# A change to a kernel

A Trainium2 kernel in raw Bass. Each change is traced through the code before it is run; then its result is given, and at the end why.

## The inputs

From the reference program:

~~~python
D_MODEL = 1024
BATCH = 1
SEQ = 512
DEPTH = 2
N_CONV_LAYERS = DEPTH // 2
N_ATTN_LAYERS = DEPTH - N_CONV_LAYERS
CONV_WIDTH = 31
HEAD_DIM = 64
N_Q_HEADS = D_MODEL // HEAD_DIM
N_KV_HEADS = 4
GQA_GROUP = N_Q_HEADS // N_KV_HEADS
WINDOW = 128
ROPE_THETA = 10000.0
N_EXPERTS = 16
N_GROUPS = 4
EXPERTS_PER_GROUP = N_EXPERTS // N_GROUPS
TOP_K = 2
D_EXPERT = D_MODEL // 2
EXPERT_BLOCK = 256
LN_EPS = 1e-5
NEG_INF = -1e30
DEEPNORM_ALPHA = (2.0 * DEPTH) ** 0.25
DEEPNORM_BETA = (8.0 * DEPTH) ** -0.25
kernel_name = "yoco_conformer_swa_sink_grouped_moe"
_drawn_inputs = setup_inputs
def setup_inputs(seed: int = 0) -> dict:
    key = jax.random.key(seed)
    ks = iter(jax.random.split(key, 32))
    f32 = jnp.float32
    def nrm(shape, scale):
        return jax.random.normal(next(ks), shape, f32) * scale
    D, E, F = D_MODEL, N_EXPERTS, D_EXPERT
    nA, nB = N_CONV_LAYERS, N_ATTN_LAYERS
    kvd = N_KV_HEADS * HEAD_DIM
    inp = {}
    inp['x'] = jax.random.normal(next(ks), (BATCH, SEQ, D), f32)
    inp['positions'] = jnp.broadcast_to(jnp.arange(SEQ, dtype=jnp.int32), (BATCH, SEQ))
    inp['conv_w1'] = nrm((nA, D, 2 * D), D ** -0.5)
    inp['conv_b1'] = nrm((nA, 2 * D), 0.02)
    inp['conv_dw'] = nrm((nA, CONV_WIDTH, D), CONV_WIDTH ** -0.5)
    inp['conv_dwb'] = nrm((nA, D), 0.02)
    inp['conv_ln_g'] = 1.0 + nrm((nA, D), 0.02)
    inp['conv_ln_b'] = nrm((nA, D), 0.02)
    inp['conv_w2'] = nrm((nA, D, D), D ** -0.5 * DEEPNORM_BETA)
    inp['conv_b2'] = nrm((nA, D), 0.02)
    inp['kv_w'] = jnp.concatenate([nrm((D, kvd), D ** -0.5),
                                   nrm((D, kvd), D ** -0.5 * DEEPNORM_BETA)], axis=1)
    inp['kv_b'] = nrm((2 * kvd,), 0.02)
    inp['attn_wq'] = nrm((nB, D, N_Q_HEADS * HEAD_DIM), D ** -0.5)
    inp['attn_bq'] = nrm((nB, N_Q_HEADS * HEAD_DIM), 0.02)
    inp['attn_sinks'] = nrm((nB, N_Q_HEADS), 1.0)
    inp['attn_wo'] = nrm((nB, N_Q_HEADS * HEAD_DIM, D), D ** -0.5 * DEEPNORM_BETA)
    inp['attn_bo'] = nrm((nB, D), 0.02)
    inp['router_w'] = nrm((D, E), D ** -0.5)
    inp['router_b'] = nrm((E,), 0.01)
    inp['moe_w_gate'] = nrm((DEPTH, E, D, F), D ** -0.5)
    inp['moe_w_up'] = nrm((DEPTH, E, D, F), D ** -0.5)
    inp['moe_w_down'] = nrm((DEPTH, E, F, D), F ** -0.5 * DEEPNORM_BETA)
    inp['ln_g'] = 1.0 + nrm((DEPTH, 2, D), 0.02)
    inp['ln_b'] = nrm((DEPTH, 2, D), 0.02)
    return inp
def setup_inputs(seed=0):
    import zlib
    import numpy as np
    out = dict(_drawn_inputs(seed))
    spreads = {}
    factors = {'conv_b1': 3.088,
     'conv_ln_g': 2.805,
     'conv_ln_b': 4.327,
     'kv_b': 3.937,
     'attn_bq': 44.364,
     'attn_sinks': 8.0}
    for name, (base, spread) in spreads.items():
        noise = np.random.default_rng([zlib.crc32(name.encode()), seed]).standard_normal(out[name].shape)
        drawn = base * np.exp(spread * noise) if base else spread * noise
        out[name] = __import__('jax').numpy.asarray(drawn.astype(out[name].dtype))
    for name, factor in factors.items():
        out[name] = (out[name] * factor).astype(out[name].dtype)
    return out
~~~

## The kernel

This version passes the check below. Parts that the changes do not touch are left out, as marked.

~~~python
import math
from contextlib import ExitStack
import concourse.bass as bass
from concourse import mybir
F32 = mybir.dt.float32
BF16 = mybir.dt.bfloat16
I32 = mybir.dt.int32
U32 = mybir.dt.uint32
ALU = mybir.AluOpType
ACT = mybir.ActivationFunctionType
AX = mybir.AxisListType
P = 128
D = 1024
S = 512
T = S // P
KD = D // P
CW = 31
HD = 64
HH = HD // 2
# ... lines 20 to 23 left out
E = 16
NG = 4
EPG = E // NG
F = D // 2
DEPTH = 2
CAP = 64
NBLK = S // CAP
TBLK = 2 * E
# ... lines 32 to 35 left out
NEG = -1e30
# ... lines 37 to 40 left out
def two_pi_parts():
    parts, rest = [], TWO_PI
    for bits in (6, 15, 24):
        part = math.floor(rest * 2.0 ** bits) / 2.0 ** bits
# ... lines 45 to 48 left out
def trunk(nc, x_in, positions, conv_w1, conv_b1, conv_dw, conv_dwb, conv_ln_g, conv_ln_b,
          conv_w2, conv_b2, kv_w, kv_b, attn_wq, attn_bq, attn_sinks, attn_wo, attn_bo,
          router_w, router_b, moe_w_gate, moe_w_up, moe_w_down, ln_g, ln_b, out):
# ... lines 52 to 58 stand in the diff
        def sb(name, shape, dt=F32):
            return ctx.enter_context(nc.sbuf_tensor(name, shape, dt))
        def sem(name):
            return ctx.enter_context(nc.semaphore(name))
# ... lines 63 to 71 left out
        ident = sb("ident", [P, P])
        upper = sb("upper", [P, P], BF16)
        ones = sb("ones", [P, P], BF16)
        mask = sb("mask", [P, 2 * P])
        rbrow = sb("rbrow", [P, E])
# ... lines 77 to 83 left out
        tokid = sb("tokid", [P, T], U32)
# ... lines 85 to 113 stand in the diff
        mxs = sb("mxs", [P, NQ])
# ... lines 115 to 119 left out
        def view(at, *shape):
            n = math.prod(shape)
            v = arena[:, at:at + n]
            if len(shape) == 2:
                v = v.rearrange("p (a b) -> p a b", a=shape[0])
            if len(shape) == 3:
                v = v.rearrange("p (a b c) -> p a b c", a=shape[0], b=shape[1])
            return v
# ... lines 128 to 152 left out
        sg = [view(4608 + i * 256, 256) for i in range(3)]
        hh = [view(5376 + i * 256, 256) for i in range(3)]
# ... lines 155 to 164 stand in the diff
        s_rows = sem("s_rows")
# ... lines 166 to 170 left out
        s_dc = sem("s_dc")
        s_tokinit = sem("s_tokinit")
# ... lines 173 to 187 left out
        s_xa = sem("s_xa")
# ... lines 189 to 194 left out
        s_C = sem("s_C")
        s_cadd = sem("s_cadd")
        s_ln = sem("s_ln")
        s_xst = sem("s_xst")
# ... lines 199 to 208 stand in the diff
        s_tokr = sem("s_tokr")
        s_tokf = sem("s_tokf")
        s_tokt = sem("s_tokt")
        s_tokT = sem("s_tokT")
# ... lines 213 to 215 left out
        s_idx = sem("s_idx")
# ... lines 217 to 242 left out
        s_yg = [sem(f"s_yg{i}") for i in range(2)]
# ... lines 244 to 251 left out
        bank_read = [sem(f"bank_read{i}") for i in range(3)]
# ... lines 253 to 274 left out
        gate_src = moe_w_gate.rearrange("l e (p k) f -> p (l e) (k f)", k=KD)
# ... lines 276 to 286 stand in the diff
            bank, n = place[u]
            if n > 1:
                pe.wait_ge(bank_read[bank - 5], n - 1)
        def full(eng, u):
            bank, n = place[u]
            eng.wait_ge(bank_full[bank - 5], n)
            return bank
        def taken(eng, u):
            bank, n = place[u]
            eng.wait_ge(bank_read[bank - 5], n)
# ... lines 297 to 312 left out
        def _(sp):
# ... lines 314 to 336 left out
            sp.wait_ge(s_g1, 2)
            gate(0, 0, 0)
            sp.wait_ge(s_g1, 4)
            up(0, 0, 0)
            sp.wait_ge(s_pec, 1)
            down(0, 0, 0)
            sp.wait_ge(s_pec, 2)
            gate(0, 1, 1)
            sp.wait_ge(s_C, T)
            up(0, 1, 1)
            down(0, 1, 1)
# ... lines 348 to 353 stand in the diff
            sp.wait_ge(s_gud, E)
            sp.dma_start(slot(3, KD), wo_src[:, :, 0:512]).then_inc(s_wo[0], 16)
            sp.dma_start(slot(4, KD), wo_src[:, :, 512:1024]).then_inc(s_wo[1], 16)
            sp.wait_ge(s_dn, E)
# ... lines 358 to 368 left out
        def _(pe):
# ... lines 370 to 421 left out
            def stage_c(t):
# ... lines 423 to 426 left out
                if t >= 1:
                    pe.wait_ge(s_cadd, t)
                for h in range(2):
                    for c in range(KD):
                        last = pe.matmul(ps[:, 4 + h, :], hc[t % 2][:, c, :],
                                         slot(4 + c // 4, 4)[:, c % 4, h * 512:(h + 1) * 512],
# ... lines 433 to 447 stand in the diff
            stage_b(0)
# ... lines 449 to 454 stand in the diff
                    stage_a(t + 2)
# ... lines 456 to 473 stand in the diff
                last.then_inc(signal, 1)
            def half_products(bank, act, w, signal, first=None):
# ... lines 476 to 489 left out
            def experts(l):
# ... lines 491 to 573 left out
# ... lines 574 to 580 stand in the diff
                free(pe, u)
                bank = place[u][0]
                if kind in ("Xa", "Da"):
                    pe.wait_ge(s_ln, (T if kind == "Xa" else 2 * T) + t + 1)
# ... lines 585 to 602 left out
                elif kind in ("QTa", "QTb"):
                    h = "ab".index(kind[2])
                    pe.wait_ge(s_qr, 2 * t + h + 1)
                    for j in range(4):
                        i = 8 * h + 2 * j
                        last = pe.transpose(ps[:, bank, j * P:(j + 1) * P],
                                            qr[:, i:i + 2, :].rearrange("p a b -> p (a b)"), ident[:, :])
                elif kind in ("W0", "W1"):
# ... lines 611 to 613 left out
# ... lines 614 to 619 stand in the diff
                    for k in range(KD):
                        last = pe.matmul(ps[:, bank, 0:E], xTt[:, k, :], rw[:, k, :],
                                         start=(k == 0), stop=(k == KD - 1))
                last.then_inc(bank_full[bank - 5], 1)
# ... lines 624 to 663 left out
            for t in range(T):
# ... lines 665 to 675 left out
# ... lines 676 to 682 stand in the diff
# ... lines 683 to 685 left out
            def own(ins):
                done[0] += 1
                ins.then_inc(s_dc, 1)
                dve.wait_ge(s_dc, done[0])
# ... lines 690 to 737 left out
            def norm_conv(t, n):
                dve.wait_ge(s_At, t + 1)
                moments(lambda h: ps[:, h, :], n, s_mv)
                dve.wait_ge(s_rs, n + 1)
                dve.wait_ge(s_mv, n + 1)
                if t >= 2:
                    dve.wait_ge(s_Bt, t - 1)
                dve.tensor_scalar(ntok[t % 2], ps[:, 0:2, :].rearrange("p a b -> p (a b)"), mv[:, n, 0:1],
                                  rstd[:, n:n + 1], ALU.subtract, ALU.mult).then_inc(s_nt, 1)
            def norm_x(t, n, l, which):
                xt = x_sb[:, t, :]
                moments(lambda h: x_sb[:, t, h * 512:(h + 1) * 512], n, s_mv)
                dve.wait_ge(s_mv, n + 1)
                own(dve.scalar_tensor_tensor(out=xt, in0=xt, scalar=mv[:, n, 0:1], in1=lnrow[:, which, 0, :],
                                             op0=ALU.subtract, op1=ALU.mult))
                dve.wait_ge(s_rs, n + 1)
                dve.scalar_tensor_tensor(out=xt, in0=xt, scalar=rstd[:, n:n + 1], in1=lnrow[:, which, 1, :],
                                         op0=ALU.mult, op1=ALU.add).then_inc(s_ln, 1)
            def add_product(t, bank, signal, count):
                for h in range(2):
                    ins = dve.tensor_tensor(x_sb[:, t, h * 512:(h + 1) * 512], x_sb[:, t, h * 512:(h + 1) * 512],
# ... lines 759 to 791 stand in the diff
                dve.tensor_tensor(gs[:, 2, :], c, d, ALU.max)
                own(dve.tensor_tensor(gs[:, 3, :], c, d, ALU.min))
                dve.tensor_tensor(gs[:, 4, :], gs[:, 0, :], gs[:, 2, :], ALU.max)
                dve.tensor_tensor(gs[:, 1, :], gs[:, 1, :], gs[:, 3, :], ALU.max)
# ... lines 796 to 832 stand in the diff
                own(dve.tensor_reduce(more, cmp7[:, :, :], AX.X, ALU.add))
                dve.tensor_copy(extra[:, l, :], more[0:1, :]).then_inc(s_extra, 1)
                own(dve.tensor_tensor(extras_before[:, :, :], before[:, :, :],
                                      more.unsqueeze(1).to_broadcast([P, E, E]), ALU.mult))
                own(dve.tensor_reduce(first, extras_before[:, :, :], AX.X, ALU.add))
# ... lines 838 to 857 stand in the diff
# ... lines 858 to 861 left out
                def gated(e, b, later):
# ... lines 863 to 866 left out
                    dve.tensor_tensor(hh[b], sg[b], ps[:, 2, 0:256], ALU.mult).then_inc(s_h, 1)
# ... lines 868 to 906 left out
            def combine(l, n):
                for t in range(T):
                    b = t % 2
                    dve.wait_ge(s_yg[b], 32 * (2 * l + t // 2 + 1))
                    y0, y1 = yg[b]
                    own(dve.tensor_scalar(y0, y0, gate_w[:, 0, t:t + 1], None, ALU.mult))
                    own(dve.scalar_tensor_tensor(out=y0, in0=y1, scalar=gate_w[:, 1, t:t + 1], in1=y0,
                                                 op0=ALU.mult, op1=ALU.add))
                    dve.scalar_tensor_tensor(out=x_sb[:, t, :], in0=x_sb[:, t, :], scalar=ALPHA, in1=y0,
# ... lines 916 to 922 stand in the diff
            dve.wait_ge(s_ropeT, 1)
            dve.wait_ge(s_rows1, 16 * 5)
            def rotate(t, src, heads, dst, tmp):
# ... lines 926 to 933 left out
                dve.tensor_tensor(ta, hi, cs, ALU.mult)
                own(dve.tensor_tensor(tb, lo, sn, ALU.mult))
# ... lines 936 to 941 stand in the diff
                if kind == "KV":
# ... lines 943 to 945 left out
                    dve.tensor_tensor(k_sb, ps[:, bank, 0:KVD], kvrow[:, 0:KVD], ALU.add
                                      ).then_inc(bank_read[bank - 5], 1)
# ... lines 948 to 951 left out
                elif kind in ("Q0", "Q1"):
# ... lines 953 to 955 left out
                    dve.tensor_tensor(q_sb, ps[:, bank, :], bqrow[:, h * 512:(h + 1) * 512], ALU.add
                                      ).then_inc(bank_read[bank - 5], 1)
                    taken(dve, u)
                    part = qr[:, 8 * h:8 * h + 8, :]
                    rotate(t, q_sb.rearrange("p (h d) -> p h d", h=8), 8,
                           (part[:, :, 0:HH], part[:, :, HH:HD]), tq).then_inc(s_qr, 1)
                elif kind in ("W0", "W1"):
# ... lines 963 to 965 left out
                    dve.tensor_tensor(half_x, half_x, ps[:, bank, :], ALU.add).then_inc(bank_read[bank - 5], 1)
                    if h == 1:
                        taken(dve, ("W0", t))
# ... lines 969 to 975 stand in the diff
# ... lines 976 to 979 left out
                sv = pr[m % 2][:, :, lo:256]
                dve.scalar_tensor_tensor(out=sv, in0=sc, scalar=1.0 / math.sqrt(HD),
                                         in1=mask[:, lo:256].unsqueeze(1).to_broadcast([P, GQ, 256 - lo]),
                                         op0=ALU.mult, op1=ALU.add).then_inc(s_ss, 1)
# ... lines 984 to 1011 left out
# ... lines 1012 to 1018 stand in the diff
        @block.scalar
        def _(act):
            g = ctx.enter_context(act.register("act_extra"))
            act.reg_mov(g, 1)
            nth = ctx.enter_context(act.register("act_nth"))
# ... lines 1024 to 1065 left out
            def silu_conv(t):
                act.wait_ge(s_Bt, t + 1)
                if t >= 2:
                    act.wait_ge(s_C, t - 1)
                for c in range(KD):
                    ins = act.activation(hc[t % 2][:, c, :], ps[:, 2 + c // 4, (c % 4) * P:(c % 4 + 1) * P], ACT.Silu,
                                         bias=prmT[:, PBET + c:PBET + c + 1], scale=prmT[:, PGAM + c:PGAM + c + 1])
                ins.then_inc(s_hc, 1)
            def normed(t):
                act.wait_ge(s_ln, t + 1)
                act.dma_start(xd_rows[:, t, :], x_sb[:, t, :]).then_inc(s_xst, 16)
# ... lines 1077 to 1082 stand in the diff
                    silu_conv(t + 1)
# ... lines 1084 to 1087 left out
            norm_rows(1, 0, s_rows1)
# ... lines 1089 to 1100 stand in the diff
                    act.wait_ge(s_gate, e + (M0 + 1))
# ... lines 1102 to 1143 left out
                with act.Fori(0, (E - 4) // 2) as i:
# ... lines 1145 to 1147 left out
                    silu(2 * i + 5, 1, True)
# ... lines 1149 to 1155 stand in the diff
                into = {"Xa": xTt[:, 0:4, :], "Xb": xTt[:, 4:8, :], "Da": xTt[:, 0:4, :], "Db": xTt[:, 4:8, :],
                        "KT": kT[:, :, t * P:(t + 1) * P], "QTa": qT[t % 2][:, 0:4, :],
                        "QTb": qT[t % 2][:, 4:8, :]}.get(kind)
# ... lines 1159 to 1164 stand in the diff
                                   ).then_inc(bank_read[bank - 5], 1)
# ... lines 1166 to 1205 left out
                keep_o(t, NKV - 1)
# ... lines 1207 to 1213 stand in the diff
                act.dma_start(out_rows[:, t, :], x_sb[:, t, :]).then_inc(s_out, 16)
            act.wait_ge(s_out, 16 * T)
        @block.gpsimd
        def _(pool):
# ... lines 1218 to 1223 left out
            def own(ins):
                done[0] += 1
                ins.then_inc(s_pc, 1)
                pool.wait_ge(s_pc, done[0])
            own(pool.memset(ident[:, :], 0.0))
            pool.affine_select(out=ident[:, :], in_=ident[:, :], compare_op=ALU.not_equal, fill=1.0, base=0,
                               pattern=[[-1, P]], channel_multiplier=1).then_inc(s_pool0, 1)
            pool.memset(half[:, :], -0.5)
            pool.memset(cv[:, KD - 1, :], 0.0)
# ... lines 1233 to 1240 stand in the diff
            own(pool.memset(before[:, :, :], 1.0))
            pool.affine_select(out=before[:, :, :], in_=before[:, :, :], compare_op=ALU.is_gt, fill=0.0, base=0,
                               pattern=[[1, E], [-1, E]], channel_multiplier=0)
            own(pool.memset(mask[:, :], 0.0))
            pool.affine_select(out=mask[:, 0:P], in_=mask[:, 0:P], compare_op=ALU.is_gt, fill=NEG, base=0,
                               pattern=[[1, P]], channel_multiplier=-1)
            pool.affine_select(out=mask[:, P:2 * P], in_=mask[:, P:2 * P], compare_op=ALU.is_ge, fill=NEG, base=0,
                               pattern=[[-1, P]], channel_multiplier=1)
            pool.iota(tokid[:, :], pattern=[[P, T]], base=0, channel_multiplier=1)
            exact = {"allow_small_or_imprecise_dtypes": True}
# ... lines 1251 to 1256 stand in the diff
            own(ins)
            pool.wait_ge(s_x0T, T)
            pool.wait_ge(s_rows, 16 * 8)
            for t in range(T):
                own(pool.tensor_scalar(x_sb[:, t, :], x_sb[:, t, :], ALPHA, None, ALU.mult))
                pool.tensor_tensor(x_sb[:, t, :], x_sb[:, t, :], resrow, ALU.add).then_inc(s_xa, 1)
            pool.wait_ge(s_prC, 1)
            for c in range(DVE_TILES, KD):
                pool.wait_ge(s_g1, c if c < KD - 1 else KD)
                pool.affine_select(out=diag(c), in_=dwT[:, c, 0:CW].unsqueeze(2).to_broadcast([P, CW, P]),
                                   compare_op=ALU.is_equal, fill=0.0, base=0, pattern=[[0, CW], [-1, P]],
                                   channel_multiplier=1).then_inc(s_diag, 1)
# ... lines 1269 to 1279 left out
            pool.tensor_scalar(tmp, ang, 0.5, math.pi / 2, ALU.mult, ALU.add).then_inc(s_rope, 1)
            pool.wait_ge(s_sin, 1)
            sv, cv_ = rope_w[:, 1, :], rope_w[:, 3, :]
# ... lines 1283 to 1286 left out
            pool.tensor_scalar(cflat, cflat, -2.0, 1.0, ALU.mult, ALU.add).then_inc(s_ropeT, 1)
            def inverse_std(n):
# ... lines 1289 to 1307 stand in the diff
                                        in_offset=bass.IndirectOffsetOnAxis(ap=idx[:, idx_col:idx_col + 1], axis=0)
                                        ).then_inc(signal, 16)
            def experts(l):
                M0 = E * l
# ... lines 1312 to 1318 stand in the diff
                    gather_x(xg[b], b, s_xg[b])
# ... lines 1320 to 1328 stand in the diff
                            pool.wait_ge(s_oidx, now)
# ... lines 1330 to 1339 stand in the diff
                    extras(2 * i + 1)
# ... lines 1341 to 1343 left out
            def combine(l, n):
                stored = in_register(pool, r_pool, pool.snap(g, min_val=1, max_val=4096) * 32)
# ... lines 1346 to 1351 stand in the diff
                    for j in range(2):
                        pool.indirect_dma_start(out=yg[t % 2][j], out_offset=None, in_=y_dram[:, :],
                                                in_offset=bass.IndirectOffsetOnAxis(ap=rowi[:, j, t:t + 1], axis=0)
                                                ).then_inc(s_yg[t % 2], 16)
                gather_y(0)
                gather_y(1)
                for t in range(T):
# ... lines 1359 to 1365 stand in the diff
            for t in range(T):
                full(pool, ("Xa", t))
                full(pool, ("Xb", t))
# ... lines 1369 to 1375 stand in the diff
        'conv_w2', 'conv_b2', 'kv_w', 'kv_b', 'attn_wq', 'attn_bq', 'attn_sinks', 'attn_wo', 'attn_bo',
# ... lines 1377 to 1389 left out
    for i, (shape, dtype) in enumerate(_OUTS):
# ... lines 1391 to 1396 left out
~~~

## The check

Each version is built for the chip and then run in the instruction-level simulator with its race detector on. The run must end, and the outputs must be finite and agree with the reference within bounds. A version can fail by a data race, a semaphore race, a deadlock, NaN or inf, wrong values, a read of memory that it has not written, or a refusal by the build. The simulator fills memory that was never written with NaN and refuses most reads of bytes that still belong to an earlier tile. The race detector takes semaphore waits and drains, with what follows from them, as order. Queue order serves between TensorE's matmuls and transposes, except in the row-tile case below; on another engine it does not order a compute instruction's write after an earlier compute instruction's read, whatever the distance. It also counts as data races, when nothing orders them, two engines on one PSUM bank and 32-partition quadrant, reads included; two matmuls from different row tiles of one tiling mode into one bank and quadrant; and two Pool instructions in which different Q7 cores both read or both write the same 16 partitions, the cores being counted from each operand's start partition. A wait on an engine's compute instruction covers its earlier compute instructions. Most reads of SBUF or PSUM bytes last written under another tensor's name are refused, padding included.

## Change 1, to the kernel above

~~~diff
--- before.py
+++ after.py
@@ -52,7 +52,7 @@
     x_rows = x_in.rearrange("a (t p) d -> p (a t) d", p=P)
     out_rows = out.rearrange("a (t p) d -> p (a t) d", p=P)
     x_dram = nc.dram_tensor("x_dram", [S, D], F32).ap()
-    tok_dram = nc.dram_tensor("tok_dram", [TBLK * CAP, 1], U32).ap()
+    tok_dram = nc.dram_tensor("tok_dram", [E * S, 1], U32).ap()
     y_dram = nc.dram_tensor("y_dram", [TBLK * CAP, D], F32).ap()
     xd_rows = x_dram.rearrange("(t p) d -> p t d", p=P)
     with ExitStack() as ctx:
@@ -85,29 +85,34 @@
         ramp4 = sb("ramp4", [P, NG])
         ramp16 = sb("ramp16", [P, E])
         ebase = sb("ebase", [P, E])
+        tbase = sb("tbase", [P, E])
         thr = sb("thr", [P, NBLK - 1])
-        zidx = sb("zidx", [P, TBLK * CAP // P], U32)
         half = sb("half", [P, 1])
         mv = sb("mv", [P, NLN, 2])
         vareps = sb("vareps", [P, NLN])
         rstd = sb("rstd", [P, NLN])
         bns = sb("bns", [P, 2, 6])
-        lgs = sb("lgs", [P, T, E])
+        rankf = sb("rankf", [P, T, E])
         aff = sb("aff", [P, T, E])
-        gsm = sb("gsm", [P, 4, T])
-        onehot = [sb(f"onehot{j}", [P, T, E]) for j in range(2)]
+        sel, seln, r1 = (sb(name, [P, E]) for name in ("sel", "seln", "r1"))
+        r2, r3 = (sb(name, [P, 2, E]) for name in ("r2", "r3"))
+        gs = sb("gs", [P, 5, NG])
+        gsm = sb("gsm", [P, 2])
+        onehot = sb("onehot", [P, 2, T, E])
         gatev = sb("gatev", [P, 2, T])
         gsum = sb("gsum", [P, T])
         gate_w = sb("gate_w", [P, 2, T])
         mask_b = sb("mask_b", [P, T, E], BF16)
         rowf = sb("rowf", [P, 2, T])
         rowi = sb("rowi", [P, 2, T], U32)
+        placef = sb("placef", [P, 2])
+        place_i = sb("place_i", [P, 2, T], U32)
         cntf = sb("cntf", [P, 4, E])
         before = sb("before", [P, E, E])
         extra = sb("extra", [1, DEPTH, E], I32)
-        tok_r = sb("tok_r", [TBLK, CAP], U32)
-        tok_f = sb("tok_f", [TBLK, CAP])
-        tokT = sb("tokT", [CAP, TBLK], U32)
+        tok_r = sb("tok_r", [E * NBLK, CAP], U32)
+        tok_f = sb("tok_f", [E * NBLK, CAP])
+        tokT = sb("tokT", [CAP, E * NBLK], U32)
         idx = sb("idx", [CAP, 3], U32)
         exs = sb("exs", [P, 2, NQ])
         negm = sb("negm", [P, NQ])
@@ -155,10 +160,10 @@
         hT = [view(6144 + i * 256, 2, P) for i in range(3)]
         ysb = [view(6912 + i * S, S) for i in range(3)]
         yg = [[view(8448 + (2 * i + j) * D, D) for j in range(2)] for i in range(2)]
-        selv, seln, r1, r2 = (view(8448 + i * T * E, T, E) for i in range(4))
-        gs = view(8448 + 4 * T * E, 5, T * NG)
-        cmp7 = view(8448 + 6 * T * E, E, NBLK - 1)
-        extras_before = view(8448 + 8 * T * E, E, E)
+        rows_t = view(8448, T, E)
+        rows_j = view(8448 + T * E, 2 * T, E)
+        cmp7 = view(8448 + 3 * T * E, E, NBLK - 1)
+        extras_before = view(8448 + 5 * T * E, E, E)
         ps = ctx.enter_context(nc.psum_tensor("ps", [P, 8, 512], F32))
         s_x = [sem(f"s_x{t}") for t in range(T)]
         s_small = sem("s_small")
@@ -199,10 +204,11 @@
         s_Dt = sem("s_Dt")
         s_xTt = sem("s_xTt")
         s_lg = sem("s_lg")
-        s_lgc = sem("s_lgc")
         s_aff = sem("s_aff")
         s_mask = sem("s_mask")
         s_rank = sem("s_rank")
+        s_rankc = sem("s_rankc")
+        s_place = sem("s_place")
         s_rowi = sem("s_rowi")
         s_extra = sem("s_extra")
         s_scat = sem("s_scat")
@@ -276,11 +282,13 @@
         up_src = moe_w_up.rearrange("l e (p k) f -> p (l e) (k f)", k=KD)
         down_src = moe_w_down.rearrange("l e (j p) n -> p (l e) j n", p=P)
         def fillers(t):
-            plan = [("Xa Xb", "KV"), ("Q0", "W0"), ("Q1", "KT W1"), ("QTa Da Db", "QTb E")]
-            return [tuple([(u, t + 1 if u[0] in "XKQ" else t - 1) for u in part.split()
-                           if (t + 1 < T if u[0] in "XKQ" else t >= 1)] for part in pair) for pair in plan]
+            plan = [("Xa Xb", "KV R"), ("Q0", "W0"), ("Q1", "KT W1"), ("QTa Da Db", "QTb E")]
+            units = [[[(u, t + (1 if u[0] in "XKQ" else -2 if u == "R" else -1)) for u in part.split()]
+                      for part in pair] for pair in plan]
+            return [tuple([(u, n) for u, n in part if 0 <= n < T] for part in pair) for pair in units]
         first_units = [(u, 0) for u in "Xa Xb KV Q0 Q1 KT QTa QTb".split()]
-        last_units = [(u, T - 1) for u in "W0 W1 Da Db E".split()]
+        last_units = [("W0", T - 1), ("W1", T - 1), ("R", T - 2), ("Da", T - 1), ("Db", T - 1), ("E", T - 1),
+                      ("R", T - 1)]
         order = first_units + [u for t in range(T) for pair in fillers(t) for part in pair for u in part] + last_units
         place = {u: (5 + i % 3, i // 3 + 1) for i, u in enumerate(order)}
         def free(pe, u):
@@ -348,6 +356,8 @@
             experts_from_2(0)
             sp.wait_ge(s_gud, E - 1)
             sp.dma_start(slot(0, KD), kv_src).then_inc(s_wkv, 16)
+            for b in range(2):
+                sp.wait_ge(s_yg[b], 32 * 2)
             sp.dma_start(slot(1, KD), wq_src[:, :, 0:512]).then_inc(s_wq[0], 16)
             sp.wait_ge(s_dn, E - 1)
             sp.dma_start(slot(2, KD), wq_src[:, :, 512:1024]).then_inc(s_wq[1], 16)
@@ -433,15 +443,30 @@
                                          start=(c == 0), stop=(c == KD - 1))
                 last.then_inc(s_C, 1)
             def stage_d(t):
-                n = t
                 pe.wait_ge(s_ln, t + 1)
-                if n >= 1:
-                    pe.wait_ge(s_lgc, n)
+                if t >= 1:
+                    pe.wait_ge(s_aff, t)
+                if t >= 2:
+                    pe.wait_ge(s_rankc, t - 1)
                 transposes(6, lambda j: x_sb[:, t, j::KD], s_Dt)
-                pe.wait_ge(s_xTt, n + 1)
+                pe.wait_ge(s_xTt, t + 1)
                 for k in range(KD):
                     last = pe.matmul(ps[:, 6, 0:E], xTt[:, k, :], rw[:, k, :], start=(k == 0), stop=(k == KD - 1))
                 last.then_inc(s_lg, 1)
+            def rank_products(l, t, bank):
+                pe.wait_ge(s_mask, T * l + t + 1)
+                for u in range(t + 1):
+                    last = pe.matmul(ps[:, bank, 0:E], (upper if u == t else ones)[:, :], mask_b[:, u, :],
+                                     start=(u == 0), stop=(u == t))
+                if t == T - 1:
+                    for u in range(T):
+                        last = pe.matmul(ps[:, bank, E:2 * E], ones[:, :], mask_b[:, u, :],
+                                         start=(u == 0), stop=(u == T - 1))
+                return last
+            def stage_r(t):
+                if t >= 1:
+                    pe.wait_ge(s_rankc, t)
+                rank_products(0, t, 7).then_inc(s_rank, 1)
             pe.wait_ge(s_pecv, KD - DVE_TILES)
             pe.wait_ge(s_tap, (CW + 1) * DVE_TILES)
             stage_a(0)
@@ -449,6 +474,8 @@
             stage_a(1)
             for t in range(T):
                 stage_c(t)
+                if t >= 2:
+                    stage_r(t - 2)
                 if t + 1 < T:
                     stage_b(t + 1)
                 if t + 2 < T:
@@ -456,18 +483,11 @@
                 if t >= 1:
                     stage_d(t - 1)
             stage_d(T - 1)
-            def ranks(l):
-                pe.wait_ge(s_mask, l + 1)
-                for t in range(T):
-                    for u in range(t + 1):
-                        pe.matmul(ps[:, 0, t * E:(t + 1) * E], (upper if u == t else ones)[:, :], mask_b[:, u, :],
-                                  start=(u == 0), stop=(u == t))
-                for u in range(T):
-                    last = pe.matmul(ps[:, 0, T * E:(T + 1) * E], ones[:, :], mask_b[:, u, :],
-                                     start=(u == 0), stop=(u == T - 1))
-                last.then_inc(s_rank, 1)
+            stage_r(T - 2)
+            stage_r(T - 1)
+            def token_table(l):
                 pe.wait_ge(s_tokf, l + 1)
-                pe.transpose(ps[0:CAP, 1, 0:TBLK], tok_f[:, :], ident[0:TBLK, 0:TBLK]).then_inc(s_tokt, 1)
+                pe.transpose(ps[0:CAP, 1, 0:E * NBLK], tok_f[:, :], ident[:, :]).then_inc(s_tokt, 1)
             def gathered_T(src, signal):
                 for j in range(KD):
                     last = pe.transpose(ps[:, 0, j * CAP:(j + 1) * CAP], src[0:CAP, j::KD], ident[0:CAP, 0:CAP])
@@ -574,7 +594,7 @@
                 step(E - 1, E // 2 - 1, 1, last=True)
                 stage_h(E - 1, 1, last=True)
                 stage_y(E - 1, E // 2 - 1, 1)
-            ranks(0)
+            token_table(0)
             experts(0)
             def unit(u):
                 kind, t = u
@@ -614,6 +634,8 @@
                     for k in range(KD):
                         last = pe.matmul(ps[:, bank, :], oT[t % 2][:, k, :], slot(3 + h, KD)[:, k, :],
                                          start=(k == 0), stop=(k == KD - 1))
+                elif kind == "R":
+                    last = rank_products(1, t, bank)
                 else:
                     taken(pe, ("Da", t))
                     taken(pe, ("Db", t))
@@ -676,7 +698,7 @@
                 values(t, NKV - 1)
             for u in last_units:
                 unit(u)
-            ranks(1)
+            token_table(1)
             experts(1)
         @block.vector
         def _(dve):
@@ -759,33 +781,14 @@
                                             ps[:, bank + h, :], ALU.add)
                 ins.then_inc(signal, 1)
                 dve.wait_ge(signal, count)
-            def keep_logits(t):
-                dve.wait_ge(s_lg, t + 1)
-                dve.tensor_copy(lgs[:, t, :], ps[:, 6, 0:E]).then_inc(s_lgc, 1)
-            dve.wait_ge(s_rows, 16 * 8)
-            n = 0
-            norm_conv(0, n)
-            n += 1
-            norm_conv(1, n)
-            n += 1
-            for t in range(T):
-                dve.wait_ge(s_C, t + 1)
-                dve.wait_ge(s_xa, t + 1)
-                add_product(t, 4, s_cadd, t + 1)
-                norm_x(t, n, 0, 0)
-                n += 1
-                if t + 2 < T:
-                    norm_conv(t + 2, n)
-                    n += 1
-                if t >= 1:
-                    keep_logits(t - 1)
-            keep_logits(T - 1)
-            def route(l):
-                dve.wait_ge(s_aff, l + 1)
-                tg = "p t (g e) -> p (t g) e"
-                own(dve.tensor_tensor(selv[:, :, :], aff[:, :, :], rbrow[:, :].unsqueeze(1).to_broadcast([P, T, E]),
-                                      ALU.add))
-                v = selv[:, :, :].rearrange(tg, g=NG)
+            def route(l, t):
+                if l == 0:
+                    dve.wait_ge(s_aff, t + 1)
+                else:
+                    taken(dve, ("E", t))
+                at = aff[:, t, :]
+                own(dve.tensor_tensor(sel[:, :], at, rbrow[:, :], ALU.add))
+                v = sel[:, :].rearrange("p (g e) -> p g e", g=NG)
                 a, b, c, d = (v[:, :, i] for i in range(EPG))
                 dve.tensor_tensor(gs[:, 0, :], a, b, ALU.max)
                 dve.tensor_tensor(gs[:, 1, :], a, b, ALU.min)
@@ -796,37 +799,44 @@
                 own(dve.tensor_tensor(gs[:, 0, :], gs[:, 0, :], gs[:, 2, :], ALU.min))
                 own(dve.tensor_tensor(gs[:, 1, :], gs[:, 1, :], gs[:, 0, :], ALU.max))
                 own(dve.tensor_tensor(gs[:, 4, :], gs[:, 4, :], gs[:, 1, :], ALU.add))
-                def first_of_max(score, width, ramp, out, tmp):
-                    shape = [P, T, width]
-                    rampb = ramp[:, :].unsqueeze(1).to_broadcast(shape)
-                    own(dve.tensor_reduce(gsm[:, 0, :], score, AX.X, ALU.max))
-                    own(dve.tensor_tensor(tmp, score, gsm[:, 0, :].unsqueeze(2).to_broadcast(shape), ALU.is_equal))
-                    own(dve.tensor_tensor(tmp, tmp, rampb, ALU.mult))
-                    own(dve.tensor_reduce(gsm[:, 1, :], tmp, AX.X, ALU.min))
-                    own(dve.tensor_tensor(out, rampb, gsm[:, 1, :].unsqueeze(2).to_broadcast(shape), ALU.is_equal))
-                def tgv(i):
-                    return gs[:, i, :].rearrange("p (t g) -> p t g", g=NG)
-                first_of_max(tgv(4), NG, ramp4, tgv(0), tgv(1))
-                own(dve.tensor_scalar(gs[:, 1, :], gs[:, 0, :], -NEG, NEG, ALU.mult, ALU.add))
-                full = [P, T * NG, EPG]
-                sv = seln[:, :, :].rearrange(tg, g=NG)
+                def first_of_max(score, ramp, out, tmp):
+                    own(dve.tensor_reduce(gsm[:, 0:1], score, AX.X, ALU.max))
+                    own(dve.scalar_tensor_tensor(out=tmp, in0=score, scalar=gsm[:, 0:1], in1=ramp[:, :],
+                                                 op0=ALU.is_equal, op1=ALU.mult))
+                    own(dve.tensor_reduce(gsm[:, 1:2], tmp, AX.X, ALU.min))
+                    own(dve.tensor_scalar(out, ramp[:, :], gsm[:, 1:2], None, ALU.is_equal))
+                first_of_max(gs[:, 4, :], ramp4, gs[:, 0, :], gs[:, 1, :])
+                dve.tensor_scalar(gs[:, 1, :], gs[:, 0, :], -NEG, NEG, ALU.mult, ALU.add)
+                full = [P, NG, EPG]
+                sv = seln[:, :].rearrange("p (g e) -> p g e", g=NG)
                 own(dve.tensor_tensor(sv, v, gs[:, 0, :].unsqueeze(2).to_broadcast(full), ALU.mult))
                 own(dve.tensor_tensor(sv, sv, gs[:, 1, :].unsqueeze(2).to_broadcast(full), ALU.add))
-                for j in range(2):
-                    first_of_max(seln[:, :, :], E, ramp16, onehot[j][:, :, :], r1[:, :, :])
-                    own(dve.tensor_tensor(r2[:, :, :], aff[:, :, :], onehot[j][:, :, :], ALU.mult))
-                    own(dve.tensor_reduce(gatev[:, j, :], r2[:, :, :], AX.X, ALU.add))
-                    if j == 0:
-                        own(dve.scalar_tensor_tensor(out=seln[:, :, :], in0=onehot[0][:, :, :], scalar=-3e38,
-                                                     in1=seln[:, :, :], op0=ALU.mult, op1=ALU.add))
-                dve.tensor_tensor(mask_b[:, :, :], onehot[0][:, :, :], onehot[1][:, :, :], ALU.add).then_inc(s_mask, 1)
-                own(dve.tensor_tensor(gsum[:, :], gatev[:, 0, :], gatev[:, 1, :], ALU.add))
-                own(dve.reciprocal(gsum[:, :], gsum[:, :]))
-                own(dve.tensor_tensor(gate_w[:, :, :], gatev[:, :, :],
-                                      gsum[:, :].unsqueeze(1).to_broadcast([P, 2, T]), ALU.mult))
-                dve.wait_ge(s_rank, l + 1)
+                first_of_max(seln[:, :], ramp16, onehot[:, 0, t, :], r1[:, :])
+                own(dve.scalar_tensor_tensor(out=seln[:, :], in0=onehot[:, 0, t, :], scalar=-3e38, in1=seln[:, :],
+                                             op0=ALU.mult, op1=ALU.add))
+                first_of_max(seln[:, :], ramp16, onehot[:, 1, t, :], r1[:, :])
+                dve.tensor_tensor(mask_b[:, t, :], onehot[:, 0, t, :], onehot[:, 1, t, :], ALU.add).then_inc(s_mask, 1)
+                own(dve.tensor_tensor(r3[:, :, :], onehot[:, :, t, :], at.unsqueeze(1).to_broadcast([P, 2, E]),
+                                      ALU.mult))
+                own(dve.tensor_reduce(gatev[:, :, t], r3[:, :, :], AX.X, ALU.add))
+            def places(l, t, bank):
+                if l == 0:
+                    dve.wait_ge(s_rank, t + 1)
+                own(dve.tensor_tensor(r1[:, :], ps[:, bank, 0:E], tbase[:, :], ALU.add))
+                own(dve.tensor_tensor(r2[:, :, :], onehot[:, :, t, :], r1[:, :].unsqueeze(1).to_broadcast([P, 2, E]),
+                                      ALU.mult))
+                own(dve.tensor_reduce(placef[:, :], r2[:, :, :], AX.X, ALU.add))
+                dve.tensor_copy(place_i[:, :, t], placef[:, :]).then_inc(s_place, 1)
+                if t == T - 1:
+                    dve.tensor_copy(cntf[:, 0, :], ps[:, bank, E:2 * E])
+                kept = dve.tensor_copy(rankf[:, t, :], ps[:, bank, 0:E])
+                kept.then_inc(s_rankc if l == 0 else bank_read[bank - 5], 1)
+                if l == 0:
+                    dve.wait_ge(s_rankc, t + 1)
+                else:
+                    taken(dve, ("R", t))
+            def table(l):
                 count, more, first, shift = (cntf[:, i, :] for i in range(4))
-                own(dve.tensor_copy(count, ps[:, 0, T * E:(T + 1) * E]))
                 shape = [P, E, NBLK - 1]
                 own(dve.tensor_tensor(cmp7[:, :, :], count.unsqueeze(2).to_broadcast(shape),
                                       thr[:, :].unsqueeze(1).to_broadcast(shape), ALU.is_gt))
@@ -838,20 +848,48 @@
                 own(dve.scalar_tensor_tensor(out=shift, in0=first, scalar=float(CAP), in1=ebase[:, :],
                                              op0=ALU.mult, op1=ALU.subtract))
                 own(dve.tensor_scalar(shift, shift, float(CAP * (E - 1)), None, ALU.add))
-                rank = ps[:, 0, 0:T * E].rearrange("p (t e) -> p t e", e=E)
                 wide = [P, T, E]
-                own(dve.tensor_scalar(r1[:, :, :], rank, float(CAP), None, ALU.is_ge))
-                own(dve.tensor_tensor(r1[:, :, :], r1[:, :, :], shift.unsqueeze(1).to_broadcast(wide), ALU.mult))
-                own(dve.tensor_tensor(r1[:, :, :], r1[:, :, :], rank, ALU.add))
-                own(dve.tensor_tensor(r1[:, :, :], r1[:, :, :], ebase[:, :].unsqueeze(1).to_broadcast(wide), ALU.add))
+                own(dve.tensor_scalar(rows_t[:, :, :], rankf[:, :, :], float(CAP), None, ALU.is_ge))
+                own(dve.tensor_tensor(rows_t[:, :, :], rows_t[:, :, :], shift.unsqueeze(1).to_broadcast(wide), ALU.mult))
+                own(dve.tensor_tensor(rows_t[:, :, :], rows_t[:, :, :], rankf[:, :, :], ALU.add))
+                own(dve.tensor_tensor(rows_t[:, :, :], rows_t[:, :, :], ebase[:, :].unsqueeze(1).to_broadcast(wide),
+                                      ALU.add))
                 for j in range(2):
-                    own(dve.tensor_tensor(r2[:, :, :], r1[:, :, :], onehot[j][:, :, :], ALU.mult))
-                    own(dve.tensor_reduce(rowf[:, j, :], r2[:, :, :], AX.X, ALU.add))
+                    ins = dve.tensor_tensor(rows_j[:, j * T:(j + 1) * T, :], rows_t[:, :, :], onehot[:, j, :, :], ALU.mult)
+                own(ins)
+                dve.tensor_tensor(gsum[:, :], gatev[:, 0, :], gatev[:, 1, :], ALU.add)
+                own(dve.tensor_reduce(rowf[:, :, :].rearrange("p j t -> p (j t)"), rows_j[:, :, :], AX.X, ALU.add))
                 dve.tensor_copy(rowi[:, :, :], rowf[:, :, :]).then_inc(s_rowi, 1)
+                own(dve.reciprocal(gsum[:, :], gsum[:, :]))
+                dve.tensor_tensor(gate_w[:, :, :], gatev[:, :, :], gsum[:, :].unsqueeze(1).to_broadcast([P, 2, T]),
+                                  ALU.mult)
                 dve.wait_ge(s_tokr, 16 * (l + 1))
                 dve.tensor_copy(tok_f[:, :], tok_r[:, :]).then_inc(s_tokf, 1)
                 dve.wait_ge(s_tokt, l + 1)
-                dve.tensor_copy(tokT[:, :], ps[0:CAP, 1, 0:TBLK]).then_inc(s_tokT, 1)
+                dve.tensor_copy(tokT[:, :], ps[0:CAP, 1, 0:E * NBLK]).then_inc(s_tokT, 1)
+            dve.wait_ge(s_rows, 16 * 8)
+            n = 0
+            norm_conv(0, n)
+            n += 1
+            norm_conv(1, n)
+            n += 1
+            for t in range(T):
+                if t >= 2:
+                    places(0, t - 2, 7)
+                dve.wait_ge(s_C, t + 1)
+                dve.wait_ge(s_xa, t + 1)
+                add_product(t, 4, s_cadd, t + 1)
+                norm_x(t, n, 0, 0)
+                n += 1
+                if t + 2 < T:
+                    norm_conv(t + 2, n)
+                    n += 1
+                if t >= 1:
+                    route(0, t - 1)
+            places(0, T - 2, 7)
+            route(0, T - 1)
+            places(0, T - 1, 7)
+            table(0)
             def experts(l):
                 M0 = E * l
                 def copy_t(e, b, later):
@@ -916,7 +954,6 @@
                                              op0=ALU.mult, op1=ALU.add).then_inc(s_cmb, 1)
                     dve.wait_ge(s_cmb, T * l + t + 1)
                     norm_x(t, n + t, l, 1)
-            route(0)
             experts(0)
             combine(0, n)
             n += T
@@ -936,6 +973,9 @@
                 return dve.tensor_tensor(dst[1], ta, tb, ALU.add)
             def take(u, n):
                 kind, t = u
+                if kind == "E":
+                    route(1, t)
+                    return
                 if kind[0] in "XD" or kind in ("KT", "QTa", "QTb"):
                     return
                 bank = full(dve, u)
@@ -969,7 +1009,7 @@
                         taken(dve, ("W1", t))
                         norm_x(t, n + t, 1, 0)
                 else:
-                    dve.tensor_copy(lgs[:, t, :], ps[:, bank, 0:E]).then_inc(bank_read[bank - 5], 1)
+                    places(1, t, bank)
             def soft(t, kh):
                 m = NKV * t + kh
                 lo = 0 if t else P
@@ -1012,7 +1052,7 @@
             for u in last_units:
                 take(u, n)
             n += T
-            route(1)
+            table(1)
             experts(1)
             dve.wait_ge(s_rows2, 16 * 2)
             combine(1, n)
@@ -1077,6 +1117,8 @@
                 act.wait_ge(s_Dt, t + 1)
                 act.activation(xTt.rearrange("p a b -> p (a b)"), ps[:, 6:8, :].rearrange("p a b -> p (a b)"),
                                ACT.Copy).then_inc(s_xTt, 1)
+                act.wait_ge(s_lg, t + 1)
+                act.activation(aff[:, t, :], ps[:, 6, 0:E], ACT.Sigmoid).then_inc(s_aff, 1)
             silu_conv(0)
             for t in range(T):
                 if t + 1 < T:
@@ -1089,12 +1131,6 @@
             act.wait_ge(s_ropeT, 1)
             act.dma_start(bqrow, attn_bq[0].partition_broadcast(P)).then_inc(s_rows1, 16)
             act.dma_start(kvrow, kv_b.partition_broadcast(P)).then_inc(s_rows1, 16)
-            def affinities(l):
-                if l == 0:
-                    act.wait_ge(s_lgc, T)
-                else:
-                    taken(act, ("E", T - 1))
-                act.activation(aff[:, :, :], lgs[:, :, :], ACT.Sigmoid).then_inc(s_aff, 1)
             def experts(l):
                 M0 = E * l
                 def silu(e, b, later):
@@ -1149,7 +1185,6 @@
                     store(2 * i + 4, i + 2, 0, True)
                     extras(2 * i + 5)
                 store(E - 1, E // 2 - 1, 1, True)
-            affinities(0)
             experts(0)
             def take(u):
                 kind, t = u
@@ -1159,6 +1194,9 @@
                 if kind == "Da":
                     act.wait_ge(s_ln, 2 * T + t + 1)
                     act.dma_start(xd_rows[:, t, :], x_sb[:, t, :]).then_inc(s_xst, 16)
+                if kind == "E":
+                    bank = full(act, u)
+                    act.activation(aff[:, t, :], ps[:, bank, 0:E], ACT.Sigmoid).then_inc(bank_read[bank - 5], 1)
                 if into is not None:
                     bank = full(act, u)
                     act.activation(into, ps[:, bank, :].rearrange("p (j n) -> p j n", j=4), ACT.Copy
@@ -1207,7 +1245,6 @@
             for u in last_units:
                 take(u)
             norm_rows(1, 1, s_rows2)
-            affinities(1)
             experts(1)
             for t in range(T):
                 act.wait_ge(s_ln, 3 * T + t + 1)
@@ -1233,8 +1270,8 @@
             pool.memset(hpad[:, :, 0:CW - 1], 0.0).then_inc(s_pool0, 1)
             pool.wait_ge(s_small, 16 * 6)
             pool.tensor_copy(pos_f[:, :], pos_i[:, :]).then_inc(s_rope, 1)
-            own(pool.memset(zidx[:, :], 0))
-            pool.dma_start(tok_dram.rearrange("(p n) a -> p (n a)", p=P), zidx[:, :]).then_inc(s_tokinit, 16)
+            own(pool.memset(tok_r[:, :], 0))
+            pool.dma_start(tok_dram.rearrange("(p n) a -> p (n a)", p=P), tok_r[:, :]).then_inc(s_tokinit, 16)
             own(pool.memset(ones[:, :], 1.0))
             pool.affine_select(out=upper[:, :], in_=ones[:, :], compare_op=ALU.is_gt, fill=0.0, base=0,
                                pattern=[[1, P]], channel_multiplier=-1)
@@ -1251,6 +1288,7 @@
             pool.iota(ramp4[:, :], pattern=[[1, NG]], base=-NG, channel_multiplier=0, **exact)
             pool.iota(ramp16[:, :], pattern=[[1, E]], base=-E, channel_multiplier=0, **exact)
             pool.iota(ebase[:, :], pattern=[[CAP, E]], base=0, channel_multiplier=0, **exact)
+            pool.iota(tbase[:, :], pattern=[[S, E]], base=0, channel_multiplier=0, **exact)
             own(pool.iota(thr[:, :], pattern=[[CAP, NBLK - 1]], base=CAP, channel_multiplier=0, **exact))
             for i in range(HH):
                 ins = pool.memset(invf[:, i:i + 1], float(THETA ** (-2.0 * i / HD)))
@@ -1289,19 +1327,17 @@
                 pool.wait_ge(s_mv, n + 1)
                 own(pool.tensor_scalar(vareps[:, n:n + 1], mv[:, n, 1:2], EPS, None, ALU.add))
                 pool.tensor_tensor(rstd[:, n:n + 1], vareps[:, n:n + 1], half[:, :], ALU.pow).then_inc(s_rs, 1)
-            for n in range(2 * T):
-                inverse_std(n)
-            def rows_of_tokens(l):
-                if l == 0:
+            def scatter(l, t):
+                if l == 0 and t == 0:
                     pool.wait_ge(s_tokinit, 16)
-                pool.wait_ge(s_rowi, l + 1)
-                for t in range(T):
-                    for j in range(2):
-                        pool.indirect_dma_start(out=tok_dram[:, :],
-                                                out_offset=bass.IndirectOffsetOnAxis(ap=rowi[:, j, t:t + 1], axis=0),
-                                                in_=tokid[:, t:t + 1], in_offset=None).then_inc(s_scat, 16)
+                pool.wait_ge(s_place, T * l + t + 1)
+                for j in range(2):
+                    pool.indirect_dma_start(out=tok_dram[:, :],
+                                            out_offset=bass.IndirectOffsetOnAxis(ap=place_i[:, j, t:t + 1], axis=0),
+                                            in_=tokid[:, t:t + 1], in_offset=None).then_inc(s_scat, 16)
+            def token_table(l):
                 pool.wait_ge(s_scat, 16 * 2 * T * (l + 1))
-                pool.dma_start(tok_r[:, :], tok_dram.rearrange("(p n) a -> p (n a)", p=TBLK)).then_inc(s_tokr, 16)
+                pool.dma_start(tok_r[:, :], tok_dram.rearrange("(p n) a -> p (n a)", p=E * NBLK)).then_inc(s_tokr, 16)
                 pool.wait_ge(s_tokT, l + 1)
             def gather_x(where, idx_col, signal):
                 pool.indirect_dma_start(out=where[0:CAP, :], out_offset=None, in_=x_dram[:, :],
@@ -1312,7 +1348,7 @@
                 def gather(e, b, later):
                     if later or l > 0:
                         pool.wait_ge(s_xt, e + (M0 - 1))
-                    pool.tensor_copy(idx[:, b:b + 1], tokT[:, bass.ds(e, 1)]).then_inc(s_idx, 1)
+                    pool.tensor_copy(idx[:, b:b + 1], tokT[:, bass.ds(e * NBLK, 1)]).then_inc(s_idx, 1)
                     count = in_register(pool, r_pool, e + (M0 + 1))
                     pool.wait_ge(s_xst, 16 * T * (l + 1))
                     pool.wait_ge(s_idx, count)
@@ -1320,9 +1356,10 @@
                 def extras(e):
                     n = pool.value_load(extra[0:1, l, bass.ds(e, 1)], min_val=0, max_val=NBLK - 1)
                     with pool.If(n > 0):
+                        pool.reg_mov(nth, 1)
                         with pool.Fori(0, n):
                             now = pool.snap(g, min_val=1, max_val=4096)
-                            column = pool.snap(nth, min_val=0, max_val=E - 2) + E
+                            column = pool.snap(nth, min_val=1, max_val=NBLK - 1) + e * NBLK
                             pool.wait_ge(s_oxt, now)
                             pool.tensor_copy(idx[:, 2:3], tokT[:, bass.ds(column, 1)]).then_inc(s_oidx, 1)
                             pool.wait_ge(s_xst, 16 * T * (l + 1))
@@ -1330,10 +1367,9 @@
                             gather_x(xg[2], 2, s_oxg)
                             pool.reg_add(g, g, 1)
                             pool.reg_add(nth, nth, 1)
-                pool.wait_ge(s_extra, l + 1)
-                pool.reg_mov(nth, 0)
                 gather(0, 0, False)
                 gather(1, 1, False)
+                pool.wait_ge(s_extra, l + 1)
                 extras(0)
                 with pool.Fori(0, (E - 2) // 2) as i:
                     gather(2 * i + 2, 0, True)
@@ -1346,6 +1382,7 @@
                 for b in range(2):
                     pool.wait_ge(s_y[b], 32 * 8 * (l + 1))
                 pool.wait_ge(s_oy, stored)
+                pool.wait_ge(s_rowi, l + 1)
                 def gather_y(t):
                     if T * l + t >= 2:
                         pool.wait_ge(s_cmb, T * l + t - 1)
@@ -1359,7 +1396,13 @@
                     if t + 2 < T:
                         gather_y(t + 2)
                     inverse_std(n + t)
-            rows_of_tokens(0)
+            for n in range(2 * T):
+                if n >= 2 * T - 2:
+                    scatter(0, n - (2 * T - 2))
+                inverse_std(n)
+            for t in range(2, T):
+                scatter(0, t)
+            token_table(0)
             experts(0)
             combine(0, 2 * T)
             pool.wait_ge(s_rows1, 16 * 5)
@@ -1369,7 +1412,10 @@
                 own(pool.tensor_scalar(x_sb[:, t, :], x_sb[:, t, :], ALPHA, None, ALU.mult))
                 pool.tensor_tensor(x_sb[:, t, :], x_sb[:, t, :], resrow, ALU.add).then_inc(s_xb, 1)
                 inverse_std(3 * T + t)
-            rows_of_tokens(1)
+                if t >= 1:
+                    scatter(1, t - 1)
+            scatter(1, T - 1)
+            token_table(1)
             experts(1)
             combine(1, 4 * T)
 _INS = ['x', 'positions', 'conv_w1', 'conv_b1', 'conv_dw', 'conv_dwb', 'conv_ln_g', 'conv_ln_b',
~~~

### Trace

1. The diff, hunk by hunk.
- `tok_dram` grows to `E * S` = 8192 rows.
- SBUF: `tbase`, `rankf`, `place_i`, `r3` and others are added; `zidx` and `lgs` go. `tok_r`, `tok_f` become [128, 64] and `tokT` [64, 128].
- Arena views: `rows_t`, `rows_j`, `cmp7`, `extras_before`, all from 8448.
- Semaphores: `s_lgc` goes; `s_rankc` and `s_place` come.
- `fillers` and `last_units` gain unit `R` in rotating banks 5 to 7.
- SP waits `s_yg[b]` >= 64 before `slot(1, KD)`.
- PE: `stage_d` has new waits; `rank_products`, `stage_r` (bank 7) and `token_table` are added.
- DVE: `route(l, t)`, `places` and `table` replace the batched `route`.
- ACT: a sigmoid per tile reads bank 6, or unit E's bank.
- Pool: `tok_r` is the zero source; there is `tbase`, `scatter` per tile, table columns `e * NBLK`, and a later `s_rowi` wait.

2. Table indices. `place = rank + 512*e`; with 64 columns a row, expert e occupies rows 8e to 8e+7. `tokT` column `e * NBLK` is block 0, and extra block `nth` = 1..7 is column 8e+nth. The largest is 127, inside [64, 128]. `reg_mov(nth, 1)` restarts it per expert. The DMA of `tok_r` to 8192 rows gives 64 per partition, which matches. The packed y rows still come from `rowi`. This closes.

3. Initialisation. `own(pool.memset(tok_r...))` completes before the `s_tokinit` DMA reads it. `token_table` writes `tok_r` only after all scatters, the first of which waited `s_tokinit` 16. `tbase` is an iota placed before the `own(pool.iota(thr...))`, whose wait covers earlier instructions. Closed.

4. Selection. `ramp16` runs -16..-1. `(score == max) * ramp` followed by a min gives the first maximum; `ramp == min` gives the one-hot. The unowned `gs[:, 1, :]` write is followed by an owned multiply, whose wait covers it before the add reads it. `mask_b` and the next op `r3` touch different bytes. `seln` for the second pick is owned first. Closed.

5. Accumulation flags. At t = 3 `rank_products` finishes columns 0:16, then opens a new group on columns 16:32 of the same bank. By the Trainium skill's PSUM page the first flag clears bits, not data; the first group is already finished, so its sums stay. Closed.

6. Bank 7 in layer 0. ACT reads `ps[:, 6:8, :]` as the transposed tile, so `stage_d` writes banks 6 and 7 (8 transposes of 128 columns). `stage_r` writes bank 7 columns 0:16, read by DVE in `places(0, t, 7)`. The PE order by hand is:
- t=0: C0, B1, A2.
- t=1: C1, B2, A3, D0.
- t=2: C2, R0, B3, D1.
- t=3: C3, R1, D2.
- After the loop: D3, R2, R3.
Two questions arise: does R wait for ACT's read of bank 7, and does D wait for DVE's read of the ranks?

7. R after D. R0 follows D0, in which PE waited `s_xTt` >= 1, the increment of ACT's read of banks 6 and 7. R1 follows D1 with `s_xTt` >= 2, and R2 follows D3 with 4. R1 also waits `s_rankc` >= 1. This side closes.

8. D after R, first case. D1 comes after R0. Its waits are `s_ln` >= 2, `s_aff` >= 1, and, since `if t >= 2` is false, no `s_rankc` wait. The DVE order is:
- loop t=1: add_product(1), norm_x(1) (`s_ln` = 2), norm_conv(3), route(0,0) (`s_mask` = 1).
- loop t=2: places(0,0,7), then add_product(2) and norm_x(2).
So `s_ln` = 2 is raised before route(0,0), hence before `places` can begin. `s_aff` = 1 is ACT's work on D0, also earlier than R0.

9. Could something between R0 and D1 carry the order? B3 sits there, with part of its code left out. Its input is `ntok` for tile 3, from norm_conv(3), which DVE issues before route(0,0). Its banks 2 and 3 are freed by ACT's silu of tile 2, fed from norm_conv(2) at DVE t=0. Neither data dependence needs places(0,0). The printed `stage_d` holds its waits in full up to `transposes`, a shared helper called with a bank, a source and a signal. No printed line orders DVE's `ps[:, 7, 0:E]` reads before the D1 transposes.

10. The overlap in time. `places(0,0)` makes its first rank read into `r1`, then three owned or dependent small operations, and only then `kept`, which reads bank 7 again into `rankf` and increments `s_rankc`. Meanwhile PE has only eight B3 transposes and four bank-6 transposes ahead of its first bank-7 write. Both engines are then on bank 7, all quadrants. The PSUM page calls a TensorE write against a VectorE read in one bank and quadrant a collision, and the last read could fetch transposed x instead of ranks.

11. Second case, D2 after R1. D2 waits `s_rankc` >= t - 1 = 1, `s_ln` >= 3 and `s_aff` >= 2. The read of R1 is places(0,1,7) at DVE loop t=3, which raises `s_rankc` to 2. `s_ln` = 3 comes from norm_x(2) at DVE t=2, before it. The count 1 covers only R0's read, so D2 can overwrite R1's ranks. D3 waits for 2 and no R lies between D2 and D3, so that one closes.

12. Progress. R0 needs `s_mask` 1 from route(0,0), which needs `s_aff` 1 after D0, all ahead of it. DVE places(0,0) needs R0, whose C2 needs `s_cadd` 2 from DVE t=1. R2 and R3 need masks 3 and 4, with places(2) between them on DVE. Pool runs scatter(0,0) before inverse_std(6), and `s_place` 1 precedes norm_x(2); scatter(0,1) before inverse_std(7) is alike. No cycle appears.

13. Layer 1. `R` units go through `free`, `full` and `bank_read`. `places(1, t, bank)` increments `bank_read` on `kept`, after the count copy, so the wait covers all its reads. E's reader is now ACT's sigmoid, and `route(1, t)` takes it via `taken(dve, ("E", t))`. R(t-2) comes after E(t-2) in the order. SP's `s_yg` threshold is 4 gathers x 16 = 64 per b, equal to 32*2. Closed.

14. Weighing. Table layout, selection, rotation and progress hold. The bank 7 reuse in layer 0 stands open in two places: D1 without any rank wait, and D2 with a count one short. Both arise on the straight-line schedule, before any output exists. The forecast is a data race on PSUM bank 7 between PE transposes and DVE rank reads; wrong ranks would follow only behind it.

Verdict before the run: it fails with a data race (chance of passing: 5 in 100).

### Result

The version failed with a data race.

~~~text
PsumBankConflict: PSUM bank conflict (core 0): DVE READ(ps) and the earlier PE WRITE(ps) both use PSUM bank 7, partitions 0-31, and nothing orders them: the earlier instruction is PE instruction #369 and engine DVE is only synchronized with PE instructions through #353.
Prior Instruction I-588 :  PE Matmult out=[dt.float32@ps_set+3968:[[4096, 128], [1, 128]]] in=[dt.float32@ident_set:[[128, 128], [1, 128]], dt.float32@x_sb_set+1031:[[4096, 128], [8, 128]]] start_tensor_calc=True stop_tensor_calc=True is_transpose=True tile_size=(128, 128) tile_position=(0, 0)  update:S[s_Dt]++1
Current Instruction I-4578 : DVE TensorTensor wait:S[s_rank]>=1 out=[dt.float32@r1_set:[[16, 128], [1, 16]]] in=[dt.float32@ps_set+3584:[[4096, 128], [1, 16]], dt.float32@tbase_set:[[16, 128], [1, 16]]] op=AluOpType.add  update:S[s_dc]++1
~~~

## Trying a fix

Step 8 found it, and step 11 its twin. PE #369 writes `ps` 3968, bank 7, from `x_sb` 1031, so it is D1's last transpose; I-4578, waiting `s_rank` >= 1, is the `r1` read of `places(0, 0, 7)`. D1 needs `s_rankc` 1 and D2 needs 2.

~~~diff
--- before.py
+++ after.py
@@ -447,6 +447,6 @@
                 if t >= 1:
                     pe.wait_ge(s_aff, t)
-                if t >= 2:
-                    pe.wait_ge(s_rankc, t - 1)
+                if t >= 1:
+                    pe.wait_ge(s_rankc, min(t, T - 2))
                 transposes(6, lambda j: x_sb[:, t, j::KD], s_Dt)
                 pe.wait_ge(s_xTt, t + 1)
~~~

D1, D2 and D3 now wait for counts 1, 2 and 2, so every rank read ends before bank 7 is rewritten. The cap matters: R2 follows D3, and a count of 3 there would deadlock. DVE reaches `places(0, 0, 7)` and `places(0, 1, 7)` before anything that needs D1 or D2, so no cycle forms. The risk left is a fault the first one hid, in left-out lines or in the new table; it looks smaller than the chance of passing. Chance of passing: 86 in 100.

The patched version passed the check.

The message and the pass bear out that D1 lacked a wait. D2 had one, with a count one short: that rests on the code, since it had no message of its own and both waits were mended in one run. It proves nothing of a chip, where the patched version was not run. The wait cures the fault, but also holds back bank 6 transposes that touch no ranks. "DVE reaches `places(0, 0, 7)` and `places(0, 1, 7)` before anything that needs D1 or D2" is false: `route(0, 1)` needs D1 and precedes `places(0, 1, 7)`. D1 waits only for count 1.

## Why change 1 failed

The deciding rule, from the check and the Trainium skill's PSUM page, is that two engines on one bank and quadrant need an order. Before the change no rank lay in bank 7: `ranks(l)` used bank 0, and `s_xTt` ordered ACT's read of the transposes. A chip could be harmed too: the page measures `PSUM_COLLISION` and wrong reads for a TensorE write against a VectorE read.

The trace in hindsight. The forecast was right, by the right cause, and step 8 decided it. Step 10 looked to the later reads of `places`, while the message names the first, into `r1`. Step 9 rested partly on the left-out lines of `stage_b`; the message settles that doubt, since it finds no order between D1's last transpose and the DVE read. Step 11's second case was not run to a message of its own, and the patched version raises that wait too. Its pass agrees with steps 12 and 13 on progress and layer 1, as far as the simulator goes.

To carry over. When a new PE result shares a PSUM bank with an existing transpose stage, write out the PE order and check, for each later write to that bank, that its waits, or what follows from them, cover the reader of the latest result, including the first trips that an `if t >= 2` skips.
